# A change to a kernel

A Trainium2 kernel in Tile. Each change is traced through the code before it is run; then its result is given, and at the end why.

## The inputs

From the reference program:

~~~python
D_MODEL = 1024
BATCH = 1
SEQ = 512
DEPTH = 2
N_MIXERS = 3
N_SSD_LAYERS = (DEPTH + 2) // N_MIXERS
N_S5_LAYERS = (DEPTH + 1) // N_MIXERS
N_DSA_LAYERS = DEPTH // N_MIXERS
NORM_EPS = 1e-6
FFN_DIM = 2816
SSD_INNER = 2 * D_MODEL
SSD_HEAD_DIM = 64
SSD_HEADS = SSD_INNER // SSD_HEAD_DIM
SSD_GROUPS = 8
SSD_HEADS_PER_GROUP = SSD_HEADS // SSD_GROUPS
SSD_STATE = 128
SSD_CONV = 4
SSD_CONV_DIM = SSD_INNER + 2 * SSD_GROUPS * SSD_STATE
SSD_PROJ = SSD_INNER + SSD_CONV_DIM + SSD_HEADS
SCAN_CHUNK_MAX = 256
S5_GROUP_WIDTH = 16
S5_GROUPS = D_MODEL // S5_GROUP_WIDTH
S5_STATE = 64
ATTN_HEADS = 16
ATTN_HEAD_DIM = D_MODEL // ATTN_HEADS
IDX_HEADS = 8
IDX_DIM = 64
TOPK_MAX = 256
QUERY_BLOCK = 128
ROPE_THETA = 10000.0
DSA_Q = ATTN_HEADS * ATTN_HEAD_DIM
DSA_PROJ = DSA_SPLITS[-1] + IDX_HEADS
kernel_name = "hybrid_ssd_s5_dsa_macaron"
~~~

The reference program's inputs, by name, type and shape:

~~~text
x: float32 [1, 512, 1024]
ffn1_norm: float32 [2, 1024]
ffn1_w_in: float32 [2, 1024, 5632]
ffn1_w_out: float32 [2, 2816, 1024]
mix_norm: float32 [2, 1024]
ffn2_norm: float32 [2, 1024]
ffn2_w_in: float32 [2, 1024, 5632]
ffn2_w_out: float32 [2, 2816, 1024]
ssd_in_proj: float32 [1, 1024, 6176]
ssd_conv_w: float32 [1, 4, 4096]
ssd_conv_b: float32 [1, 4096]
ssd_dt_bias: float32 [1, 32]
ssd_a_log: float32 [1, 32]
ssd_d: float32 [1, 32]
ssd_gate_norm: float32 [1, 2048]
ssd_out_proj: float32 [1, 2048, 1024]
s5_b_re: float32 [1, 64, 64, 16]
s5_b_im: float32 [1, 64, 64, 16]
s5_c_re: float32 [1, 64, 16, 64]
s5_c_im: float32 [1, 64, 16, 64]
s5_lam_re: float32 [1, 64, 64]
s5_lam_im: float32 [1, 64, 64]
s5_log_step: float32 [1, 64]
s5_d: float32 [1, 1024]
s5_glu_w: float32 [1, 1024, 2048]
s5_glu_b: float32 [1, 2048]
dsa_in_proj: float32 [0, 1024, 1736]
dsa_out_proj: float32 [0, 1024, 1024]
final_norm: float32 [1024]
~~~

## The kernel

This version passes the check below. Parts that the changes do not touch are left out, as marked.

~~~python
import math
from contextlib import ExitStack
import concourse.bass as bass
import concourse.tile as tile
from concourse import mybir
from concourse.masks import make_identity
from concourse._compat import with_exitstack
F32 = mybir.dt.float32
F32R = mybir.dt.float32r
I32 = mybir.dt.int32
AF = mybir.ActivationFunctionType
OP = mybir.AluOpType
AX = mybir.AxisListType
T = 512
D = 1024
KD = 8
FF = 2816
FT = 22
# ... lines 19 to 22 left out
MAN = {mybir.EngineType.PE}
STAGES = ["f1_0", "ssd", "f2_0", "f1_1", "s5", "f2_1"]
@with_exitstack
def trunk_kernel(ctx, tc, x, ffn1_norm, ffn1_w_in, ffn1_w_out, mix_norm, ffn2_norm, ffn2_w_in, ffn2_w_out,
# ... lines 27 to 30 left out
    V, S, G, PE = nc.vector, nc.scalar, nc.gpsimd, nc.tensor
    const = ctx.enter_context(tc.tile_pool(name="const", bufs=1))
    wpool = ctx.enter_context(tc.tile_pool(name="wpool", bufs=3))
    hpool = ctx.enter_context(tc.tile_pool(name="hpool", bufs=8))
    work = ctx.enter_context(tc.tile_pool(name="work", bufs=2))
    psum = ctx.enter_context(tc.tile_pool(name="psum", bufs=4, space=bass.MemoryType.PSUM))
    dram = ctx.enter_context(tc.tile_pool(name="dram", bufs=1, space=bass.MemoryType.DRAM))
    def mm_ps():
        return psum.tile([128, 512], F32, tag="mm", name="mm", bufs=4)
    def aux_ps():
        return psum.tile([128, 512], F32, tag="aux", name="aux", bufs=4)
    def paced(dst, src):
        tc.keep_in_program_order(nc.sync.dma_start(dst, src))
    def rows_ap(src, r0, n, w=128):
        return bass.AP(tensor=src.tensor, offset=src.offset + r0 * w, ap=[[w, n], [1, w]])
# ... lines 46 to 56 left out
    xT = [const.tile([128, T], F32, name=f"xT{d}") for d in range(KD)]
    pre_es, xin_es = ExitStack(), ExitStack()
    pre = pre_es.enter_context(tc.tile_pool(name="pre0", bufs=2))
    xin = xin_es.enter_context(tc.tile_pool(name="xin", bufs=1))
    xt4 = xin.tile([128, 4, D], F32, name="xt4")
    def x_in(j, eng):
        js = slice(j * 256, j * 256 + 256)
        tc.keep_in_program_order(eng.dma_start(xt4[:, :, js], x[0].rearrange("(t p) d -> p t d", p=128)[:, :, js]))
    vrow = [xin.tile([n, 128], F32, name=f"vrow{i}") for i, n in enumerate((104, 128, 18, 16))]
    cols = [const.tile([128, v.shape[0]], F32, name=f"cols{i}") for i, v in enumerate(vrow)]
    C = {"f1": (3, 0), "cw": (1, 0), "sd": (2, 0), "dtb": (2, 16), "al": (2, 17)}
    def cols_of(i):
        n = vrow[i].shape[0]
        p = aux_ps()
        PE.transpose(p[:, :n], vrow[i], ident[0:n, 0:n])
# ... lines 72 to 76 left out
    for nm, src, n in (("mix", mix_norm, 16), ("f2", ffn2_norm, 16), ("fin", final_norm, 8),
                       ("gn", ssd_gate_norm, 16), ("cb", ssd_conv_b, 32), ("gb", s5_glu_b, 16)):
        G.dma_start(vrow[0][r:r + n], rows_ap(src, 0, n))
        C[nm] = (0, r)
        r += n
    G.dma_start(vrow[1], rows_ap(ssd_conv_w, 0, 128))
    sdr = xin.tile([16, 2], F32, name="sdr")
    G.dma_start(sdr, rows_ap(ssd_d, 0, 16, 2))
    for i, src in enumerate((ssd_dt_bias, ssd_a_log)):
        G.dma_start(vrow[2][16 + i:17 + i].rearrange("a (q h) -> a q h", q=4),
                    bass.AP(tensor=src.tensor, offset=src.offset, ap=[[32, 1], [0, 4], [1, 32]]))
# ... lines 88 to 91 left out
    def col(nm, j=0, n=1):
        i, r0 = C[nm]
        return cols[i][:, r0 + j:r0 + j + n]
    def both(*fs):
        return lambda: [f() for f in fs]
    def newton_rsqrt(ps4, n, scale):
        v = work.tile([128, 16], F32, name="nw_v")[:, :n]
        hv = work.tile([128, 16], F32, name="nw_h")[:, :n]
        y = work.tile([128, 16], F32, name="nw_y")[:, :n]
        a = work.tile([128, 16], F32, name="nw_a")[:, :n]
        V.tensor_scalar(v, ps4, scale, EPS, op0=OP.mult, op1=OP.add)
        V.tensor_scalar(hv, v, -0.5, None, op0=OP.mult)
        V.tensor_scalar(a.bitcast(I32), v.bitcast(I32), 1, None, op0=OP.logical_shift_right)
        V.tensor_scalar(y.bitcast(I32), a.bitcast(I32), -1, 0x5f3759df, op0=OP.mult, op1=OP.add)
        for _ in range(3):
# ... lines 107 to 110 left out
    def compact_sum(accs, p=None, first=True, last=True):
        p = p or aux_ps()
        for i, acc in enumerate(accs):
            for c in range(4):
                for q in range(4):
                    PE.matmul(p[q * 32:(q + 1) * 32, c:c + 1], acc[:, c * 128 + q * 32:c * 128 + q * 32 + 32],
                              ones[:, 0:1], start=first and i == 0 and c == 0, stop=last and i == len(accs) - 1,
                              skip_group_check=True)
        return p
    def bcast_rows(y4):
        p = aux_ps()
        for c in range(4):
            PE.transpose(p[:, c * 128:(c + 1) * 128], y4[:, c:c + 1].to_broadcast([128, 128]), ident)
        return p
    class Prep:
        def __init__(self, kind, gain, sink=None):
            self.kind, self.gain, self.sink = kind, gain, sink
            self.H, self.L = [None] * KD, [None] * KD
            self.acc = None
            self.later = []
        def square(self, d):
            sq = work.tile([128, T], F32, name="sq")
            S.activation(sq, xT[d], AF.Square)
            if d == 0:
                self.acc = work.tile([128, T], F32, name="acc", bufs=1)
                V.tensor_copy(self.acc, sq)
            elif d < KD - 1:
                V.tensor_tensor(self.acc, self.acc, sq, op=OP.add)
            else:
                self.sq = sq
        def take(self, d):
            g = col(self.gain[0], self.gain[1] + d)
            if self.kind == "hilo":
                h = hpool.tile([128, T], F32R, name="hH")
                S.activation(h, xT[d], AF.Copy, scale=g)
                lo = hpool.tile([128, T], F32R, name="hL")
                V.scalar_tensor_tensor(lo, xT[d], g, h.bitcast(F32), op0=OP.mult, op1=OP.subtract)
                self.H[d], self.L[d] = h, lo
                self.square(d)
            else:
                self.square(d)
                self.later.append(self.sink(d, g))
        def sums(self):
            self.ps = compact_sum([self.acc, self.sq])
        def flush(self):
            while self.later:
                self.later.pop(0)()
# ... lines 158 to 164 stand in the diff
        i = (eng or nc.sync).dma_start(st, src.rearrange("(k p) c -> p k c", p=128))
        return st, i
    def load_w(src, kt, eng=None):
        return split_w(fetch_w(src, kt, eng)[0], kt)
    def split_w(st, kt):
        hi = wpool.tile([128, KD, 128], F32R, name="whi", bufs=3)[:, :kt]
        S.copy(hi, st)
        lo = wpool.tile([128, KD, 128], F32R, name="wlo", bufs=3)[:, :kt]
        V.tensor_tensor(lo, st, hi.bitcast(F32), op=OP.subtract)
        return hi, lo
    def proj(ps, w, H, L, first=True, last=True):
        hi, lo = w
        n = len(H)
        for k in range(n):
            PE.matmul(ps, hi[:, k], H[k], start=first and k == 0, stop=False)
            PE.matmul(ps, hi[:, k], L[k], start=False, stop=False)
            PE.matmul(ps, lo[:, k], H[k], start=False, stop=last and k == n - 1)
    def ffn(pr, w_in, w_out, nxt, fill=(), ready=(), done=(), pad=0):
        fill, ready, done = list(fill), list(ready), list(done)
        def pop():
            if fill:
                fill.pop(0)()
        with tc.tile_pool(name="ffn", bufs=2) as fp:
            if pad:
                fp.tile([128, pad // 4], F32, name="pad", bufs=1)
            for a, b in PARTS:
                AH, AL = [], []
                for f in range(a, b):
                    if done:
                        pg, pu = done.pop(0)
                    else:
                        pg, pu = mm_ps(), mm_ps()
                        wg = ready.pop(0) if ready else load_w(w_in[:, f * 128:(f + 1) * 128], KD)
                        proj(pg, wg, pr.H, pr.L)
                        if f == 0:
                            pr.sums()
                        wu = ready.pop(0) if ready else load_w(w_in[:, FF + f * 128:FF + (f + 1) * 128], KD)
                        proj(pu, wu, pr.H, pr.L)
                        if f == 0:
                            pr.finish()
                    gt = fp.tile([128, T], F32, name="gt")
                    V.tensor_tensor(gt, pg, pr.rbc, op=OP.mult)
                    S.activation(gt, gt, AF.Silu)
                    up = fp.tile([128, T], F32, name="up")
                    V.tensor_tensor(up, pu, pr.rbc, op=OP.mult)
                    V.tensor_tensor(up, up, gt, op=OP.mult)
                    ah = fp.tile([128, T], F32R, name="ah", bufs=8)
                    S.copy(ah, up)
                    al = fp.tile([128, T], F32R, name="al", bufs=8)
                    V.tensor_tensor(al, up, ah.bitcast(F32), op=OP.subtract)
                    AH.append(ah)
                    AL.append(al)
                    pop()
                for d in range(KD):
                    po = mm_ps()
                    proj(po, load_w(w_out[a * 128:b * 128, d * 128:(d + 1) * 128], b - a), AH, AL)
                    V.scalar_tensor_tensor(xT[d], po, 0.5, xT[d], op0=OP.mult, op1=OP.add)
                    if b == FT:
                        nxt.flush()
                        nxt.take(d)
                    pop()
            while fill:
                fill.pop(0)()
        nxt.flush()
# ... lines 229 to 234 stand in the diff
            sc = es.enter_context(tc.tile_pool(name="ssdc", bufs=1))
            sp = es.enter_context(tc.tile_pool(name="ssd", bufs=2))
            sp.tile([128, 24], F32, name="pad", bufs=1)
            def dec2():
                m = sp.tile([128, 2, T], F32, name="dec")
                return m[:, 0], m[:, 1]
            wd = wpool.tile([128, KD, 128], F32, name="wst", bufs=4)
            nc.sync.dma_start(wd[:, :, 0:32], w_in[:, 6144:6176].rearrange("(k p) c -> p k c", p=128))
            for q in range(1, 4):
                G.tensor_copy(wd[:, :, q * 32:(q + 1) * 32], wd[:, :, 0:32])
            pd = mm_ps()
            proj(pd, split_w(wd, KD), pr.H, pr.L)
            pr.sums()
            pf = mm_ps()
            proj(pf, load_w(w_in[:, 4096:4224], KD), pr.H, pr.L)
            pr.finish()
            v = sp.tile([128, T], F32, name="y")
            V.tensor_tensor(v, pd, pr.rbc, op=OP.mult)
            V.tensor_scalar(v, v, col("dtb"), None, op0=OP.add)
            ax, ex = dec2()
            V.scalar_tensor_tensor(ax, v, -1.0, v, op0=OP.mult, op1=OP.max)
            S.activation(ex, ax, AF.Exp, scale=-1.0)
            w1 = sp.tile([128, T], F32, name="cv")
            V.tensor_scalar(w1, ex, 1.0, None, op0=OP.add)
            ln = sp.tile([128, T], F32, name="y")
            S.activation(ln, w1, AF.Ln)
            rw, dt = dec2()
            S.activation(rw, ln, AF.Exp, scale=-1.0)
            V.scalar_tensor_tensor(w1, w1, -1.0, ex, op0=OP.add, op1=OP.subtract)
            V.tensor_tensor(w1, w1, rw, op=OP.mult)
            V.scalar_tensor_tensor(dt, v, 0.0, ln, op0=OP.max, op1=OP.add)
            V.tensor_tensor(dt, dt, w1, op=OP.subtract)
            acol = sc.tile([128, 1], F32, name="acol")
            S.activation(acol, col("al"), AF.Exp)
            V.tensor_scalar(acol, acol, -1.0, None, op0=OP.mult)
# ... lines 270 to 291 left out
            def cs_rows(dst, h, parts):
                n = dst.shape[-1]
                G.dma_start(dst, bass.AP(tensor=d_cs.tensor, offset=d_cs.offset + h * T + T - n,
                                         ap=[[0, parts]] + [[T, k] for k in dst.shape[1:-1]] + [[1, n]]))
# ... lines 296 to 299 left out
            def dt_tok():
                ptk = aux_ps()
                for c in range(4):
                    PE.transpose(ptk[:, c * 128:(c + 1) * 128], pack[:, c * 128:(c + 1) * 128], ident)
                V.tensor_copy(tok.rearrange("p a b -> p (a b)"), ptk)
                pds = aux_ps()
                PE.matmul(pds[:, :128], ones[0:32], dd.rearrange("p a b -> p (a b)"), start=True, stop=True)
                V.tensor_copy(decS.rearrange("p a b -> p (a b)"), pds[:, :128])
            def conv(ct):
                c0 = 2048 + ct * 128
                p = pf
                if ct != 16:
                    p = mm_ps()
                    proj(p, load_w(w_in[:, c0:c0 + 128], KD), pr.H, pr.L)
                raws.append(raws.pop(0))
                raw = raws[0]
                V.tensor_tensor(raw[:, 4:], p, pr.rbc, op=OP.mult)
                cv = sp.tile([128, T], F32, name="cv")
                S.activation(cv, raw[:, 1:T + 1], AF.Copy, scale=col("cw", ct))
                for j in range(1, 4):
                    V.scalar_tensor_tensor(cv, raw[:, 1 + j:T + 1 + j], col("cw", j * 32 + ct), cv, op0=OP.mult,
                                           op1=OP.add)
                return cv
            def silu(cv, ct, nm):
                o = sp.tile([128, T], F32, name=nm)
                S.activation(o, cv, AF.Silu, bias=col("cb", ct))
                return o
            raws = [sc.tile([128, T + 4], F32, name=f"raw{i}") for i in range(2)]
            for raw in raws:
# ... lines 329 to 331 left out
            def pop():
                if pend:
                    pend.pop(0)()
            def out_rows(a, b, last=False):
                for d in range(KD):
                    po = mm_ps()
                    proj(po, load_w(w_out[a * 128:b * 128, d * 128:(d + 1) * 128], b - a), YH[a:b], YL[a:b])
                    V.tensor_tensor(xT[d], po, xT[d], op=OP.add)
                    if last:
                        nxt.take(d)
                    pop()
            def gate(ct, nm):
                p = mm_ps()
                proj(p, load_w(w_in[:, ct * 128:(ct + 1) * 128], KD), pr.H, pr.L)
                z = sp.tile([128, T], F32, name="cv")
                V.tensor_tensor(z, p, pr.rbc, op=OP.mult)
                sz = sp.tile([128, T], F32, name=nm)
                S.activation(sz, z, AF.Silu)
                return sz
            def scan(g, BT, CT, XS, SZ):
                st = {}
                def head():
                    pcb = aux_ps()
                    for c in range(4):
                        s = slice(c * 128, (c + 1) * 128)
                        PE.matmul(pcb[:, s], BT[:, s], CT[:, s], start=True, stop=True)
                    st["cb"] = sp.tile([128, T], F32, name="cb", bufs=1)
                    S.copy(st["cb"], pcb)
                    dtx = sp.tile([128, 4, 256], F32, name="dtx", bufs=1)
                    wx = sp.tile([128, 3, 256], F32, name="wx", bufs=1)
                    for c2 in range(2):
                        px = aux_ps()
                        for c in range(2):
                            for e in range(2):
                                PE.transpose(px[:, c * 256 + e * 128:c * 256 + e * 128 + 128],
                                             XS[e][:, (2 * c2 + c) * 128:(2 * c2 + c + 1) * 128], ident)
                        pv = px.rearrange("p (c h k) -> p c h k", c=2, h=4)
                        for dst, o in ((wx, 64), (dtx, 0)):
                            n = min(2, dst.shape[1] - 2 * c2)
                            V.tensor_tensor(dst[:, 2 * c2:2 * c2 + n].rearrange("p c (h k) -> p c h k", h=4), pv[:, :n],
                                            tok[:, 2 * c2:2 * c2 + n, o + 4 * g:o + 4 * g + 4][:, :, :, None]
                                            .to_broadcast([128, n, 4, 64]), op=OP.mult)
                    pbt = aux_ps()
                    for c in range(3):
                        s = slice(c * 128, (c + 1) * 128)
                        PE.transpose(pbt[:, s], BT[:, s], ident)
                    btok = sp.tile([128, 384], F32, name="btok", bufs=1)
                    S.copy(btok, pbt[:, :384])
                    st["dtx"], st["wx"], st["bt"] = dtx, wx, btok
                def states():
                    SS = [None] * 4
                    pst = [aux_ps() for _ in range(2)]
# ... lines 384 to 422 left out
                def outp(e):
# ... lines 424 to 431 left out
                    for c in range(4):
                        for hh in range(2):
                            s = slice(c * 128, (c + 1) * 128)
                            k0 = (2 * e + hh) * 64
# ... lines 436 to 457 left out
                def sums():
                    with tc.high_priority(4000):
                        norm()
# ... lines 461 to 464 left out
            fin = []
            for g in range(NG):
                BT = silu(conv(16 + g), 16 + g, "BT")
                pop()
                CT = silu(conv(24 + g), 24 + g, "CT")
                pop()
                XS, SZ = [], []
# ... lines 472 to 480 left out
                head, pend, last = scan(g, BT, CT, XS, SZ)
# ... lines 482 to 485 left out
                fin = [last]
# ... lines 487 to 493 left out
    s5 = {}
    def s5_setup(pp, part):
        if part == 0:
            s5["H"] = dram.tile([128, 64, 128], F32, name="d_H")
            s5["P"] = dram.tile([128, 64, 256], F32, name="d_P")
            s5["t"] = [dram.tile([128, 2, 8, 64], F32, name=f"d_t{i}") for i in range(8)]
            s5["dT"] = const.tile([16, 64], F32, name="p_dT")
        d_H, d_P, d_t = s5["H"], s5["P"], s5["t"]
        st = {}
        def sm(nm, n=64):
# ... lines 504 to 525 left out
            G.dma_start(st["step"], bass.AP(tensor=s5_log_step.tensor, offset=s5_log_step.offset,
                                               ap=[[0, 128], [1, 64]]))
# ... lines 528 to 579 left out
        def lam():
            lr, li, step = st["lr"], st["li"], st["step"]
            expf(step, step)
            yield
            a, th, n, s, sh, c = sm("a"), sm("th"), sm("n"), sm("s"), sm("sh"), sm("c")
# ... lines 585 to 650 left out
            for nm, e in (("ER", ER), ("EI", EI)):
                st[nm] = pp.tile([128, 64, 8], F32, name="p_r" + nm, bufs=1)
# ... lines 653 to 657 left out
            s5["rho"] = const.tile([128, 64], F32, name="rho")
# ... lines 659 to 753 left out
        def save(names):
            for nm in names:
                s5[nm] = dram.tile(list(st[nm].shape), F32, name="d_" + nm)
# ... lines 757 to 780 left out
    def s5_sink(d, g):
        hp = s5["up"].tile([128, 8, 64], F32, name="s5u")
        S.activation(hp.rearrange("p q k -> p k q"), xT[d].rearrange("p (k q) -> p k q", q=8), AF.Copy, scale=g)
        if "u" not in s5:
            s5["u"] = [dram.tile([128, 8, 64], F32, name=f"d_u{i}") for i in range(KD)]
# ... lines 786 to 790 left out
    def in_ops(i):
        if i not in s5_in:
            sp = s5["op"]
            U = sp.tile([128, 8, 64], F32, name="U", bufs=4)
            H = sp.tile([128, 8, 128], F32, name="opH", bufs=2)
            nc.sync.dma_start(H, s5["H"][:, gs8(i)])
            nc.sync.dma_start(U, s5["u"][i].rearrange("(g c) q k -> (c q) g k", c=16))
            tb = sp.tile([128, 2, 8, 64], F32, name="tb", bufs=3)
            nc.sync.dma_start(tb, s5["t"][i])
            s5_in[i] = U, H, tb
        return s5_in[i]
    def out_ops(i, h):
        if (i, h) not in s5_out:
            P_ = s5["op"].tile([128, 4, 256], F32, name="opP", bufs=5)
            nc.sync.dma_start(P_, s5["P"][:, i * 8 + h * 4:i * 8 + h * 4 + 4])
# ... lines 806 to 809 left out
    def glu_cols(j):
        c0 = (j % 2) * D + (j // 2) * 128
        return s5_glu_w[0, :, c0:c0 + 128]
    def res_w(j):
        st = wpool.tile([128, KD, 128], F32, name="wst", bufs=4)
        nc.sync.dma_start(st, glu_cols(j).rearrange("(k p) c -> p k c", p=128))
        hi = [hpool.tile([128, 4, 128], F32R, tag="hH", name="hH") for _ in range(2)]
        lo = [hpool.tile([128, 4, 128], F32R, tag="hL", name="hL") for _ in range(2)]
        for i in range(2):
            S.copy(hi[i], st[:, 4 * i:4 * i + 4])
            V.tensor_tensor(lo[i], st[:, 4 * i:4 * i + 4], hi[i].bitcast(F32), op=OP.subtract)
        res[j] = (hi, lo)
    def s5_stage(pr, nxt):
        with ExitStack() as es:
            sp = es.enter_context(tc.tile_pool(name="s5", bufs=2))
            rm = s5["op"].tile([128, 4, 16], F32, name="rm", bufs=1)
            V.tensor_tensor(rm, kmask[:, None, :].to_broadcast([128, 4, 16]),
                            pr.y4[:, :, None].to_broadcast([128, 4, 16]), op=OP.mult)
            p = aux_ps()
            PE.matmul(p[:, 0:64], qsel, rm.rearrange("p a b -> p (a b)"), start=True, stop=True)
            rL = s5["op"].tile([128, 64], F32, name="rL", bufs=1)
            V.tensor_copy(rL, p[:, 0:64])
            GH, GL = [None] * KD, [None] * KD
            def scan(i):
                U, W, tb = in_ops(i)
                V.tensor_tensor(U, U, rL[:, None, :].to_broadcast([128, 8, 64]), op=OP.mult)
                rh = sp.tile([128, 8, 64], F32, name="rh", bufs=1)
                G.memset(rh[:, :, 0:1], 0.0)
                G.tensor_copy(rh[:, :, 1:], s5["rho"][:, gs8(i)][:, :, None].to_broadcast([128, 8, 63]))
                pb = aux_ps()
                for g in range(8):
                    s = slice(g * 64, g * 64 + 64)
                    for hf in range(2):
                        m = slice(hf * 64, hf * 64 + 64)
                        PE.matmul(pb[m, s], W[:, g, m], U[:, g], start=True, stop=True)
                z1 = sp.tile([128, T], F32, name="z1", bufs=1)
                z2 = sp.tile([128, 8, 64], F32, name="z2")
                S.copy(fl(z2)[0:64], pb[64:128])
                S.copy(fl(z2)[64:128], pb[0:64])
# ... lines 849 to 855 left out
                G.memset(v1[:, :, 0:1], 0.0)
                S.copy(v2[0:64, :, 1:64], z[64:128, :, 0:63])
                S.copy(v2[64:128, :, 1:64], z[0:64, :, 0:63])
                V.tensor_tensor(v1[:, :, 1:64], z[:, :, 0:63], tb[:, 0, :, 0:63], op=OP.mult)
                V.tensor_tensor(v2[:, :, 1:64], v2[:, :, 1:64], tb[:, 1, :, 0:63], op=OP.mult)
                V.tensor_tensor(v1[:, :, 1:64], v1[:, :, 1:64], v2[:, :, 1:64], op=OP.subtract)
                return U, v1
            def mix(i, ins, gy):
                for h in range(2):
                    py = aux_ps()
                    for w, first in ((128, True), (0, False)):
                        for g in range(4):
                            for e in range(2):
                                PE.matmul(py[e * 64:e * 64 + 64, g * 128:g * 128 + 128], ins[e][0 if first else 1][:, h * 4 + g],
                                          out_ops(i + e, h)[:, g, w:w + 128], start=first and g == 0,
                                          stop=not first and g == 3, skip_group_check=True)
                    S.activation(gy[:, :, h * 4:h * 4 + 4].rearrange("p q g c -> p g q c"),
                                 py.rearrange("p (g q c) -> p g q c", g=4, q=8), AF.Gelu_apprx_tanh)
            def channels(i, gy):
# ... lines 875 to 877 left out
                for h in range(2):
                    pt = aux_ps()
                    for q in range(4):
                        PE.transpose(pt[:, q * 128:q * 128 + 128], gy[:, h * 4 + q].rearrange("p g c -> p (g c)"), ident)
                    pv = pt.rearrange("p (q e k) -> p q e k", q=4, e=2)
                    for e in range(2):
                        gh, gl = [t_[i + e][:, h * 256:h * 256 + 256].rearrange("p (q k) -> p q k", q=4) for t_ in (GH, GL)]
                        S.copy(gh, pv[:, :, e])
                        V.tensor_tensor(gl, pv[:, :, e], gh.bitcast(F32), op=OP.subtract)
            rps = [mm_ps() for _ in range(2 * NR)]
            def glu_k(i):
                for j in range(2 * NR):
                    hi, lo = res[j]
                    proj(rps[j], (hi[i // 4][:, i % 4:i % 4 + 1], lo[i // 4][:, i % 4:i % 4 + 1]), GH[i:i + 1],
                         GL[i:i + 1], first=i == 0, last=i == KD - 1)
            def glu_out(d, pv, pg):
                sg = sp.tile([128, T], F32, tag="z2", name="sg")
                S.activation(sg, pg, AF.Sigmoid, bias=col("gb", 8 + d))
                V.scalar_tensor_tensor(sg, pv, col("gb", d), sg, op0=OP.add, op1=OP.mult)
                xv = xT[d].rearrange("p (k q) -> p q k", q=8)
                V.tensor_tensor(xv, xv, sg.rearrange("p (q k) -> p q k", q=8), op=OP.add)
                nxt.take(d)
            ins = {}
            for i in range(0, KD + 2, 2):
                if i < KD:
# ... lines 903 to 905 left out
                    mix(i - 2, ins[i - 2], gy)
                if i >= 4:
                    glu_k(i - 4)
                    glu_k(i - 3)
                if i:
                    channels(i - 2, gy)
            p0, w0 = aux_ps(), load_w(glu_cols(2 * NR), KD, eng=G)
            n0 = KD - 2
            proj(p0, [w_[:, :n0] for w_ in w0], GH[:n0], GL[:n0], last=False)
            for i in (KD - 2, KD - 1):
                glu_k(i)
            proj(p0, [w_[:, n0:] for w_ in w0], GH[n0:], GL[n0:], first=False)
            for d in range(NR):
                glu_out(d, rps[2 * d], rps[2 * d + 1])
            for d in range(NR, KD):
                pp = []
                for j in (2 * d, 2 * d + 1):
                    if j == 2 * NR:
                        pp.append(p0)
                        continue
                    pp.append(aux_ps() if d in (2, 3) else mm_ps())
                    proj(pp[-1], load_w(glu_cols(j), KD, eng=G), GH, GL)
                glu_out(d, *pp)
    fin = {}
    def fin_sink(d, g):
        if "o" not in fin:
            fin["o"] = fin["p"].tile([128, 4, D], F32, name="fo", bufs=1)
        xg = fin["p"].tile([128, T], F32, name="xg")
        S.activation(xg, xT[d], AF.Copy, scale=g)
        def rows():
            p = aux_ps()
            for t in range(4):
                PE.transpose(p[:, t * 128:(t + 1) * 128], xg[:, t * 128:(t + 1) * 128], ident)
            V.tensor_copy(fin["o"][:, :, d * 128:(d + 1) * 128], p.rearrange("p (t c) -> p t c", t=4))
        return rows
# ... lines 941 to 947 stand in the diff
        if st == "s5":
            s5["op"] = op_es.enter_context(tc.tile_pool(name="s5op", bufs=2))
            s5["up"] = up_es.enter_context(tc.tile_pool(name="s5u", bufs=2))
            return Prep("s5", ("mix", 8), s5_sink)
        L = int(st[-1])
        return Prep("hilo", (st[:2], 8 * L))
    stages = list(STAGES)
    stages.append(None)
    prep = prep_for(stages[0])
    pre0 = s5_setup(pre, 0)
    wq = []
    def first_w(j, eng):
        c0 = (j % 2) * FF + (j // 2) * 128
        st_, ins = fetch_w(ffn1_w_in[0][:, c0:c0 + 128], KD, eng)
        tc.keep_in_program_order(ins)
        wq.append(st_)
    first_w(0, nc.sync)
    x_in(1, nc.sync)
    first_w(1, nc.sync)
    x_in(2, nc.sync)
    x_in(3, nc.sync)
    first_w(2, nc.sync)
    first_w(3, nc.sync)
    done = [(mm_ps(), mm_ps()) for _ in range(2)]
    with tc.manual_schedule(engines={mybir.EngineType.Activation, mybir.EngineType.DVE, mybir.EngineType.PE}):
        xps, w = {}, {}
        def turn(d):
            xps[d] = aux_ps()
            for t in range(4):
                PE.transpose(xps[d][:, t * 128:(t + 1) * 128], xt4[:, t, d * 128:(d + 1) * 128], ident)
        def split_x(d):
            p, g = xps[d], col(prep.gain[0], prep.gain[1] + d)
            prep.H[d] = hpool.tile([128, T], F32R, name="hH")
            S.activation(prep.H[d], p, AF.Copy, scale=g)
            prep.L[d] = hpool.tile([128, T], F32R, name="hL")
            V.scalar_tensor_tensor(prep.L[d], p, g, prep.H[d].bitcast(F32), op0=OP.mult, op1=OP.subtract)
        def part(i, j, k, n=1):
            proj(done[i][j], [w_[:, k:k + n] for w_ in w[2 * i + j]], prep.H[k:k + n], prep.L[k:k + n], first=k == 0,
                 last=k + n == KD)
        S.activation(warm, ones[:, 0:1], AF.Copy, scale=ones[:, 0:1])
        cols_of(3)
        def keep_x(d):
            if d % 2:
                S.copy(xT[d], xps[d])
            else:
                V.tensor_copy(xT[d], xps[d])
# ... lines 994 to 999 left out
        w[0] = split_w(wq[0], KD)
# ... lines 1001 to 1005 left out
        part(0, 0, 0, 2)
        w[1] = split_w(wq[1], KD)
        part(0, 0, 2, 2)
# ... lines 1009 to 1011 left out
        part(0, 1, 0, 4)
# ... lines 1013 to 1015 left out
        w[2] = split_w(wq[2], KD)
        part(0, 0, 4, 2)
        part(0, 1, 4, 2)
        part(0, 0, 6, 2)
        for d in range(KD - 1):
            prep.square(d)
        w[3] = split_w(wq[3], KD)
        part(0, 1, 6, 2)
        part(1, 0, 0, KD)
        prep.square(KD - 1)
        prep.sums()
        part(1, 1, 0, 4)
        prep.finish()
        part(1, 1, 4, 4)
        first_w(4, nc.sync)
        ready = [split_w(wq[4], KD)]
        late_cols()
    xin_es.close()
    ffns = [s for s in stages[:-1] if s[0] == "f"]
    s5_pre = []
    if "s5" in stages:
        before = [s for s in stages[:stages.index("s5")] if s[0] == "f"]
        s5_pre = before[-3:-1]
    for i, s in enumerate(stages[:-1]):
        pr, prep = prep, prep_for(stages[i + 1])
        nxt = prep
        if s == "ssd":
            with tc.manual_schedule(engines=MAN):
                ssd(pr, nxt)
        elif s == "s5":
            with tc.manual_schedule(engines=MAN):
                s5_stage(pr, nxt)
            op_es.close()
        else:
            L = int(s[-1])
            wi, wo = (ffn1_w_in, ffn1_w_out) if s[:2] == "f1" else (ffn2_w_in, ffn2_w_out)
            if s in s5_pre[:1]:
                ffn(pr, wi[L], wo[L], nxt, fill=pre0, ready=ready, done=done, pad=224)
                pre_es.close()
            elif s in s5_pre:
                with tc.tile_pool(name="pre1", bufs=2) as pp:
                    ffn(pr, wi[L], wo[L], nxt, fill=s5_setup(pp, 1))
            elif stages[i + 1] == "s5":
                fill = [lambda: None] * 46
                for j in range(2):
                    for h in range(2):
                        fill[24 + 4 * h + 2 * j] = lambda j=j, h=h: out_ops(j, h)
                for j in range(2):
                    fill[40 + 2 * j] = lambda j=j: in_ops(j)
                fill[44] = lambda: out_ops(2, 0)
                for j in range(2 * NR):
                    fill[39 + 2 * j] = lambda j=j: res_w(j)
# ... lines 1068 to 1074 stand in the diff
        else:
            S.activation(fin["o"][:, t], fin["o"][:, t], AF.Copy, scale=prep.y4[:, t:t + 1])
        (nc.sync, nc.scalar)[t % 2].dma_start(out[0, t * 128:(t + 1) * 128, :], fin["o"][:, t])
_INS = ["x", "ffn1_norm", "ffn1_w_in", "ffn1_w_out", "mix_norm", "ffn2_norm", "ffn2_w_in", "ffn2_w_out",
        "ssd_in_proj", "ssd_conv_w", "ssd_conv_b", "ssd_dt_bias", "ssd_a_log", "ssd_d", "ssd_gate_norm",
        "ssd_out_proj", "s5_b_re", "s5_b_im", "s5_c_re", "s5_c_im", "s5_lam_re", "s5_lam_im", "s5_log_step", "s5_d",
        "s5_glu_w", "s5_glu_b", "final_norm"]
_OUTS = [((1, 512, 1024), "float32")]
def kernel(**inputs):
    import numpy as _np
    import concourse.bacc as _bacc
    import concourse.tile as _tile
    from concourse import mybir as _mybir
    from concourse.bass_utils import run_bass_kernel_spmd as _run
    nc = _bacc.Bacc("TRN2", target_bir_lowering=False, num_devices=1)
    arrays, args = {}, []
    for name in _INS:
        a = _np.ascontiguousarray(inputs[name])
        arrays[f"in_{name}_dram"] = a
        args.append(nc.dram_tensor(f"in_{name}_dram", a.shape, _mybir.dt.from_np(a.dtype), kind="ExternalInput").ap())
    for i, (shape, dtype) in enumerate(_OUTS):
        dt = _mybir.dt.from_np(_np.dtype(dtype))
        args.append(nc.dram_tensor(f"out_{i}_dram", shape, dt, kind="ExternalOutput").ap())
    with _tile.TileContext(nc, schedule_with_timeline_sim=True) as tc:
        trunk_kernel(tc, *args)
    r = _run(nc, [arrays], core_ids=[0])
    return r.results[0]["out_0_dram"]
~~~

## The check

Each version is built for the chip and then run in the instruction-level simulator with its race detector on. The run must end, and the outputs must be finite and agree with the reference within bounds. A version can fail by a data race, a semaphore race, a deadlock, NaN or inf, wrong values, a read of memory that it has not written, or a refusal by the build. The simulator fills memory that was never written with NaN and refuses most reads of bytes that still belong to an earlier tile. Tile gives a tile its slot at its first write; tiles of one tag take their slots in the order in which the code first writes them, while other ready work may be reordered; a deadlock over slots is found when the kernel is built.

## Change 1, to the kernel above

~~~diff
--- before.py
+++ after.py
@@ -158,7 +158,7 @@
         def finish(self):
             self.y4 = newton_rsqrt(self.ps[:, 0:4], 4, 1.0 / D)
             if self.kind == "hilo":
-                self.rbc = work.tile([128, T], F32, name="rbc")
+                self.rbc = work.tile([128, T], F32, name="rbc", bufs=1)
                 S.copy(self.rbc, bcast_rows(self.y4))
     def fetch_w(src, kt, eng=None):
         st = wpool.tile([128, KD, 128], F32, name="wst", bufs=4)[:, :kt]
@@ -229,6 +229,289 @@
         if nxt.kind != "hilo":
             nxt.sums()
             nxt.finish()
+    def accumulate(dst, src):
+        G.dma_start(dst, src, accum_op=OP.add)
+    ALL = {mybir.EngineType.PE, mybir.EngineType.Activation, mybir.EngineType.DVE, mybir.EngineType.Pool,
+           mybir.EngineType.SP}
+    def ffn7(pr, w_in, w_out, nxt, parts, fill=(), late=None):
+        fill = list(fill)
+        c0, c1 = slice(0, 256), slice(256, 512)
+        items, at = [], {}
+        def add(key, src, kt):
+            at[key] = len(items)
+            items.append((src, kt))
+        for p, (a, b) in enumerate(parts):
+            for f in range(a, b):
+                add(("g", f), w_in[:, f * 128:(f + 1) * 128], KD)
+                if p == 0:
+                    add(("u", f), w_in[:, FF + f * 128:FF + (f + 1) * 128], KD)
+            for d in range(KD):
+                add((p, d), w_out[a * 128:b * 128, d * 128:(d + 1) * 128], b - a)
+        raws, whole = [], {}
+        def fetch_to(j):
+            while len(raws) < min(j + 1, len(items)):
+                raws.append(fetch_w(*items[len(raws)])[0])
+        def split(j):
+            if j < len(items) and j not in whole:
+                fetch_to(j)
+                whole[j] = split_w(raws[j], items[j][1])
+        sevens = list(range(parts[0][1], FT))
+        es = ExitStack()
+        fp = es.enter_context(tc.tile_pool(name="ffn7", bufs=max(b - a for a, b in parts)))
+        es7 = ExitStack()
+        sv = es7.enter_context(tc.tile_pool(name="seven", bufs=2, side="right"))
+        TH, TL = [None] * 4, [None] * 4
+        def pop():
+            if fill:
+                fill.pop(0)()
+        def build(k):
+            st = {}
+            g0, g1 = col(pr.gain[0], pr.gain[1] + k), col(pr.gain[0], pr.gain[1] + k + 4)
+            def parts_of_u():
+                n = st["n"] = sv.tile([128, 4, 256], F32, tag="ut", name="tn", bufs=3)
+                for i, c in ((1, c0), (0, c1)):
+                    V.scalar_tensor_tensor(n[:, i], xT[k][:, c], g0, pr.rbc[:, c], op0=OP.mult, op1=OP.mult)
+            def parts_of_v():
+                n = st["n"]
+                t = st["t"] = sv.tile([128, 4, 256], F32, tag="ut", name="tt", bufs=3)
+                V.scalar_tensor_tensor(n[:, 2:4].rearrange("p j c -> p (j c)"), xT[k + 4], g1, pr.rbc, op0=OP.mult,
+                                       op1=OP.mult)
+                V.tensor_tensor(t[:, 1], n[:, 1], n[:, 0], op=OP.subtract)
+            def sums():
+                n, t = st["n"], st["t"]
+                V.tensor_tensor(t[:, 3], n[:, 3], n[:, 0], op=OP.subtract)
+                V.scalar_tensor_tensor(t[:, 2], t[:, 1], -1.0, n[:, 3], op0=OP.mult, op1=OP.subtract)
+                V.scalar_tensor_tensor(t[:, 0], t[:, 2], -1.0, n[:, 2], op0=OP.mult, op1=OP.subtract)
+            def halves(j0, j1, src):
+                if TH[k] is None:
+                    TH[k] = sv.tile([128, 7, 256], F32R, name="th", bufs=4)
+                    TL[k] = sv.tile([128, 7, 256], F32R, name="tl", bufs=4)
+                S.copy(TH[k][:, j0:j1], src)
+                V.tensor_tensor(TL[k][:, j0:j1], src, TH[k][:, j0:j1].bitcast(F32), op=OP.subtract)
+            return [parts_of_u, parts_of_v, sums, lambda: halves(0, 4, st["t"]), lambda: halves(4, 7, st["n"][:, 1:4])]
+        def mul(ps, w, j, first=False):
+            hi, lo = w
+            for k in range(4):
+                mh, ml = TH[k][:, j], TL[k][:, j]
+                PE.matmul(ps[:, c0], hi[:, k], mh, start=first and k == 0, stop=False, skip_group_check=True)
+                PE.matmul(ps[:, c0], hi[:, k], ml, start=False, stop=False, skip_group_check=True)
+                PE.matmul(ps[:, c0], lo[:, k], mh, start=False, stop=k == 3, skip_group_check=True)
+        def gated(up, sign, gt, out):
+            AH, AL = out
+            V.scalar_tensor_tensor(up, up, sign, gt, op0=OP.mult, op1=OP.mult)
+            ah = fp.tile([128, T], F32R, name="ah")
+            S.copy(ah, up)
+            al = fp.tile([128, T], F32R, name="al")
+            V.tensor_tensor(al, up, ah.bitcast(F32), op=OP.subtract)
+            AH.append(ah)
+            AL.append(al)
+        pairs = {}
+        class Pair:
+            def __init__(self, f):
+                self.f, self.W = f, {}
+                j = FF + f * 128
+                self.u = sv.tile([128, KD, 128], F32, tag="ut", name="wu", bufs=3)
+                nc.sync.dma_start(self.u, w_in[:, j:j + 128].rearrange("(k p) c -> p k c", p=128))
+            def four(self, j, src, pool=None):
+                hi = hpool.tile([128, 4, 128], F32R, tag="hH", name="hH") if pool is None else \
+                    pool.tile([128, 4, 128], F32R, name="mh")
+                S.copy(hi, src)
+                lo = hpool.tile([128, 4, 128], F32R, tag="hL", name="hL") if pool is None else \
+                    pool.tile([128, 4, 128], F32R, name="ml")
+                V.tensor_tensor(lo, src, hi.bitcast(F32), op=OP.subtract)
+                self.W[j] = hi, lo
+            def five(self):
+                self.x5 = aux_ps().rearrange("p (k c) -> p k c", k=4)
+                V.tensor_tensor(self.x5, self.u[:, 0:4], self.u[:, 4:8], op=OP.add)
+            def add7(self):
+                fetch_to(at["g", self.f])
+                self.g = raws[at["g", self.f]]
+                accumulate(self.u[:, 0:4], self.g[:, 0:4])
+            def six(self):
+                V.tensor_tensor(self.u[:, 4:8], self.x5, self.g[:, 0:4], op=OP.add)
+            def add3(self):
+                accumulate(self.u[:, 4:8], self.g[:, 4:8])
+            def s5(self):
+                self.four(5, self.x5)
+            def s4(self):
+                self.four(4, self.u[:, 4:8], sv)
+            def s6(self):
+                self.four(6, self.u[:, 4:8])
+            def s7(self):
+                self.four(7, self.u[:, 0:4])
+            def s3(self):
+                self.four(3, self.u[:, 4:8])
+            def s12(self):
+                j = at["g", self.f]
+                split(j)
+                h, lo = whole[j]
+                self.W[1], self.W[2] = (h[:, 0:4], lo[:, 0:4]), (h[:, 4:8], lo[:, 4:8])
+            def acc_u4(self):
+                S.copy(self.up[:, c1], self.A[:, c0])
+            def c22(self):
+                V.tensor_tensor(self.up[:, c1], self.up[:, c1], self.E[:, c0], op=OP.add)
+            def silu0(self):
+                S.activation(self.gt[:, c0], self.gt[:, c0], AF.Silu)
+            def silu1(self):
+                S.activation(self.gt[:, c1], self.A[:, c0], AF.Silu)
+            def c21(self):
+                V.tensor_tensor(self.up[:, c0], self.up[:, c0], self.E[:, c0], op=OP.add)
+        def new_pair():
+            if len(pairs) < len(sevens):
+                f = sevens[len(pairs)]
+                pairs[f] = Pair(f)
+        def iteration(i, prev, more, out):
+            P = pairs[i]
+            N = pairs.get(i + 1) if more else None
+            P.gt, P.up = sv.tile([128, T], F32, name="gt"), sv.tile([128, T], F32, name="up")
+            j = at["g", i]
+            new_pair()
+            fetch_to(j + 3)
+            P.A, P.B = mm_ps(), mm_ps()
+            mul(P.A, P.W[1], 4, first=True)
+            if prev:
+                prev.acc_u4()
+            if N:
+                N.five()
+                N.add7()
+            if prev:
+                prev.c22()
+            split(j + 1)
+            if N:
+                N.s12()
+                N.s5()
+            S.copy(P.gt[:, c0], P.A[:, c0])
+            if prev:
+                mul(prev.A, prev.W[3], 6)
+            if N:
+                N.s4()
+                N.six()
+            if prev:
+                prev.silu0()
+                prev.silu1()
+            P.s3()
+            mul(P.B, P.W[2], 5, first=True)
+            V.tensor_tensor(P.gt[:, c0], P.gt[:, c0], P.B[:, c0], op=OP.add)
+            if prev:
+                mul(prev.E, prev.W[4], 0)
+                prev.c21()
+            mul(P.A, P.W[6], 2)
+            if N:
+                N.s6()
+                N.add3()
+            S.copy(P.up[:, c0], P.A[:, c0])
+            if prev:
+                gated(prev.up, -1.0, prev.gt, out)
+            P.E = aux_ps()
+            mul(P.E, P.W[7], 3, first=True)
+            if N:
+                N.s7()
+            else:
+                split(j + 2)
+            mul(P.A, P.W[5], 1)
+            pop()
+        fetch_to(2)
+        split(0)
+        split(1)
+        with tc.manual_schedule(engines=ALL):
+            todo = []
+            for p, (a, b) in enumerate(parts):
+                out = AH, AL = [], []
+                prev = None
+                for f in range(a, b):
+                    if p:
+                        iteration(f, prev, f + 1 < b, out)
+                        prev = pairs[f]
+                        continue
+                    pg, pu = mm_ps(), mm_ps()
+                    proj(pg, whole[2 * f], pr.H, pr.L)
+                    split(2 * f + 2)
+                    fetch_to(2 * f + 5)
+                    gt, up = sv.tile([128, T], F32, name="gt"), sv.tile([128, T], F32, name="up")
+                    if f == 0:
+                        pr.sums()
+                    else:
+                        for _ in range(2):
+                            todo and todo.pop(0)()
+                        V.tensor_tensor(gt, pg, pr.rbc, op=OP.mult)
+                        S.activation(gt, gt, AF.Silu)
+                    proj(pu, whole[2 * f + 1], pr.H, pr.L)
+                    split(2 * f + 3)
+                    fetch_to(2 * f + 6)
+                    if f == 0:
+                        pr.finish()
+                        V.tensor_tensor(gt, pg, pr.rbc, op=OP.mult)
+                        S.activation(gt, gt, AF.Silu)
+                        for k in range(4):
+                            todo += build(k)
+                    else:
+                        for _ in range(2):
+                            todo and todo.pop(0)()
+                    V.tensor_tensor(up, pu, pr.rbc, op=OP.mult)
+                    gated(up, 1.0, gt, out)
+                    pop()
+                n = b - a
+                last = b == FT
+                pos = []
+                steps = {}
+                if not last:
+                    def step(name):
+                        return lambda: getattr(pairs[b], name)()
+                    if p == 0:
+                        new_pair()
+                        new_pair()
+                    steps = {0: ["five"], 1: ["s5"], 2: ["s4"], 3: ["add7", "six"], 4: ["s6", "add3"], 6: ["s7"],
+                             7: ["s12"]}
+                def part(d, k0, k1):
+                    h, lo = whole[at[p, d]]
+                    proj(pos[d], (h[:, k0:k1], lo[:, k0:k1]), AH[k0:k1], AL[k0:k1], first=k0 == 0, last=k1 == n)
+                for d in range(KD):
+                    j = at[p, d]
+                    pos.append(mm_ps())
+                    outs = [d]
+                    if prev and d == 0:
+                        part(0, 0, n - 1)
+                        prev.acc_u4()
+                        prev.c22()
+                        mul(prev.A, prev.W[3], 6)
+                        prev.silu0()
+                        prev.silu1()
+                        mul(prev.E, prev.W[4], 0)
+                        prev.c21()
+                        gated(prev.up, -1.0, prev.gt, out)
+                        if last:
+                            es7.close()
+                            if late:
+                                late()
+                        outs = []
+                    elif prev and d == 1:
+                        part(1, 0, n - 1)
+                        part(0, n - 1, n)
+                        part(1, n - 1, n)
+                        outs = [0, 1]
+                    else:
+                        part(d, 0, n)
+                    if d < KD - 1 or last:
+                        split(j + 2)
+                    fetch_to(j + 5)
+                    for nm in steps.get(d, ()):
+                        getattr(pairs[b], nm)()
+                    todo and todo.pop(0)()
+                    for e in outs:
+                        V.scalar_tensor_tensor(xT[e], pos[e], 0.5, xT[e], op0=OP.mult, op1=OP.add)
+                        if last:
+                            nxt.flush()
+                            nxt.take(e)
+                        pop()
+                while not last and todo:
+                    todo.pop(0)()
+            while fill:
+                fill.pop(0)()
+            nxt.flush()
+            if nxt.kind != "hilo":
+                nxt.sums()
+                nxt.finish()
+        es.close()
     def ssd(pr, nxt):
         w_in, w_out = ssd_in_proj[0], ssd_out_proj[0]
         with ExitStack() as es:
@@ -941,7 +1224,6 @@
     op_es, up_es = ExitStack(), ExitStack()
     def prep_for(st):
         if st is None:
-            fin["p"] = ctx.enter_context(tc.tile_pool(name="fin", bufs=2))
             return Prep("final", ("fin", 0), fin_sink)
         if st == "ssd":
             return Prep("hilo", ("mix", 0))
@@ -1068,7 +1350,10 @@
                 ffn(pr, wi[L], wo[L], nxt, fill=fill)
                 up_es.close()
             else:
-                ffn(pr, wi[L], wo[L], nxt)
+                def late():
+                    fin["p"] = ctx.enter_context(tc.tile_pool(name="fin", bufs=2, side="right"))
+                with tc.manual_schedule(engines=MAN):
+                    ffn7(pr, wi[L], wo[L], nxt, ((0, 5), (5, 11), (11, 17), (17, 22)), late=late)
     for t in range(4):
         if t % 2:
             V.tensor_scalar(fin["o"][:, t], fin["o"][:, t], prep.y4[:, t:t + 1], None, op0=OP.mult)
~~~

### Trace

1. Hunks in the diff's order.
 - `finish`: tag `rbc` in `work` goes from 2 slots to 1, 2048 B each.
 - `accumulate`, `ALL`, `ffn7`: new. Pool `ffn7` has bufs 6 and holds `ah`, `al`. Pool `seven`, on the right side, holds `ut` (bufs 3, shared by `tn`, `tt`, `wu`), `th` and `tl` (4 each), `gt`, `up`, `mh`, `ml` (2 each). PSUM tags `mm` and `aux` are used, 4 banks each. `hH`, `hL`, `wst`, `whi`, `wlo` are reused.
 - `prep_for(None)` no longer opens pool `fin`.
 - The last `else` calls `ffn7` with parts (0,5), (5,11), (11,17), (17,22) and with `late`, which opens `fin` on the right.

2. Which stages reach the new call? The FFN stages before `s5` are f1_0, f2_0, f1_1, and `before[-3:-1]` is [f1_0, f2_0]. f1_1 has `stages[i + 1] == "s5"`. Only f2_1 reaches `ffn7`, with `nxt.kind == "final"`.

3. `rbc` with one slot. Could the next stage's `finish` need the slot while the old tile is still needed by something behind it? Each stage writes one `rbc`, at its start. The previous stage's readers (`V.tensor_tensor(up, pu, pr.rbc, ...)` and the ssd uses) are all coded earlier and depend on nothing in the new stage. This closes.

4. Space, per partition.
 - `seven`: ut 3·4096 = 12288; th 4·7168 = 28672; tl 28672; gt and up 8192; mh and ml 8192; total 86016.
 - `ffn7`: 12·2048 = 24576.
 - wpool 16384+12288+12288 = 40960; hpool 32768; xT 16384.
 - work: sq 4096, acc 2048, rbc 2048, four nw tags 512; total 8704.
 - Sum: 209408. The Trainium skill's SBUF page gives about 208 KiB usable, so about 3400 remain.
 - Visible small constants: cols about 1088, rho 256, p_dT 256, plus `ident`, `ones`, `qsel` at probably 512 each, `kmask` 64, `warm` 32, giving about 3232. Several of those declarations are left out, so the total cannot be settled; what is printed just fits.

5. Is the seven-product algebra right? Take G0, G1, U0, U1 as K halves, B11, B12 as the top rows at c0, c1, and B21, B22 as the bottom.
 - Code: n[1]=B11, n[0]=B12, n[2]=B21, n[3]=B22; t1=B11−B12, t3=B22−B12, t2=B12−B11−B22, t0=−t2−B21.
 - Weights: W5=U0+U1, W7=U0+G0, W6=U0+U1+G0, W3=W6+G1, W4=U1.
 - These are Winograd's products with A21=−U0, A22=−U1. A ends as P1+P6+P5+P3, the gate at c1. E holds P7 when `c22` reads it, then P7+W4·t0 for `c21`. gt[c0]=P1+P2. The negative up is undone by `gated(prev.up, -1.0, ...)`. The values close.

6. Do the builders read an updated `xT`? `todo += build(k)` for four k gives 20 entries. f=0 pops none; f=1..4 pop 2+2 each, 16 in all: entries 0 to 15. Entry 15 is `parts_of_u` of k=3. Entry 16, `parts_of_v` of k=3, reads xT[7] and runs at d=0 before `V.scalar_tensor_tensor(xT[e], pos[e], ...)`. Entries 17 to 19 read only `n` and `t`. No stale or updated read occurs.

7. Tag `ut`, three slots, in code order of first writes.
 - k=0: n0, t0. k=1: n1, t1. k=2: n2, t2. After entry 14 (`halves(4, 7, ...)` of k=2) both n2 and t2 have had their last read.
 - Entry 15, second pop after `pu` at f=4: `n = st["n"] = sv.tile(..., tag="ut", name="tn", bufs=3)` and its two V writes. n3 is live. Two slots are free or become free from earlier work.
 - The f loop ends. `if p == 0: new_pair() new_pair()` builds Pair(5) and Pair(6). Each runs `self.u = sv.tile(..., tag="ut", name="wu", bufs=3)` and a `nc.sync.dma_start(self.u, ...)`. u5 and u6 take the other two slots.
 - d=0: `five` reads u5, then `todo and todo.pop(0)()` runs entry 16, whose line `t = st["t"] = sv.tile(..., tag="ut", name="tt", bufs=3)` is first written by `V.tensor_tensor(t[:, 1], n[:, 1], n[:, 0], ...)`. That is a fourth tile of the tag.

8. Can any of the three holders be let go before t3's write?
 - n3: still read by entry 17 (`V.tensor_tensor(t[:, 3], n[:, 3], n[:, 0], ...)`) and entry 19 (`halves(4, 7, st["n"][:, 1:4])`). Both follow t3's write on DVE.
 - u5: read by `s4` at d=2, `add7` at d=3, `s7` at d=6, and last by `P.s3()` in iteration 5. The DVE halves of those splits all come after t3's write.
 - u6: first read by `N.five()` in iteration 5, far later.
 Each release needs a DVE instruction coded after the blocked one.

9. Might reordering rescue it? `with tc.manual_schedule(engines=ALL)` names DVE, Activation, PE, Pool and SP, so DVE keeps code order. Tiles of one tag are first written in code order, so u5 and u6 precede t3. If u6's DMA were delayed behind a `wst` fetch, t3 would still come after it. Check that fetch: f=4 calls `fetch_to(14)` with splits done to 11, so `wst` holds 12, 13, 14; nothing there stops u5 and u6. Reading n3 and writing t3 by the same engine does not free n3. The cycle stands: t3 waits for a slot, the slot waits for DVE work behind t3. A first part of six columns would have popped all 20 entries before the pairs; with (0,5) four remain.

10. Remaining places, briefly.
 - `accumulate` is issued from `G`, the SWDGE, which the skill's DMA page requires for accumulation; source and destination are both fp32 SBUF, and the destination names each element once.
 - `fin["p"]` is set by `late` at d=0 of the last part, before the first `nxt.take` at d=1, and `seven` is closed after its last readers in `gated`.
 - PSUM: `P.E` opens with `first=True` and writes only columns c0; each of A, B, E has its own bank, so no group clears another's bits.
 - `five` gives DVE two SBUF inputs starting in the same quadrant and an fp32 PSUM output, which is legal.

11. Weighing. The algebra, DMA legality and PSUM groups hold, and space is tight but not shown to overflow. The `ut` demand of four simultaneously live tiles (n3, u5, u6, t3) over three slots is certain on every schedule. The forecast is a slot deadlock, found at the build, at the first down-projection tile of part 0.

Verdict before the run: it deadlocks (chance of passing: 4 in 100).

### Result

The version deadlocked.

~~~text
DeadlockException: Deadlock detected!
Tile wst_14560 (needed by I-14561, InstDMACopy from kernel.py::165) is waiting for a slot of tag 'wst' (without tag= or offset=, a tile's tag is its name) of pool 'wpool' (bufs=4); all of that tag's slots are held by wst_14424, wst_14465, wst_14502, wst_14530.
Tile tt_14506 (needed by I-14508, InstTensorTensor from kernel.py::279) is waiting for a slot of tag 'ut' of pool 'seven' (bufs=3); all of that tag's slots are held by tn_14469, wu_14478, wu_14480.
If the tiles on a line above must be live at the same time, raise bufs= for their tag or give some of them another tag.
  line 1383, in kernel: with _tile.TileContext(nc, schedule_with_timeline_sim=True) as tc:
~~~

## Trying a fix

Steps 7 to 9 found it: `tt_14506` is t3, and its holders `tn_14469`, `wu_14478`, `wu_14480` are n3, u5, u6. Waiting `wst_14560` follows from stalled DVE splits. The four remaining `todo` entries must precede both pairs; a fourth `ut` slot needs 4096 B against about 3400.

~~~diff
--- before.py
+++ after.py
@@ -459,4 +459,6 @@
                         return lambda: getattr(pairs[b], name)()
                     if p == 0:
+                        while todo:
+                            todo.pop(0)()
                         new_pair()
                         new_pair()
~~~

t3 is now written while only n3 must stay live. u5 takes the third slot, and u6 waits only for reads coded before it. `wst` items 12 to 14 are already fetched, so the SP wait closes no cycle, and space is unchanged. Counts for `mh`, `hH`, `whi` and `mm` in `iteration` also close. A later fault hidden by this one, such as a race around `accumulate`, remains the main risk. Chance of passing: 77 in 100.

The patched version passed the check.

The pass confirms that no slot deadlock or hidden second fault remains for the check; the patched version was not run on a chip. The patch cures the fault but gives up spreading the last four entries over d=0 to 3. "must precede both pairs" is too strong: by the slot count, draining `todo` between the two `new_pair()` calls would also leave three live tiles. That order was not run. No other place needs mending.

## Why change 1 failed

The deciding rule comes from the code and the message: on engines kept in code order, a tile's first write cannot wait for a slot whose holders are released only by later instructions of the same engine.

Before the change there was no `ut` tag and no queue of deferred builds. f2_1 ran the plain `ffn`, whose weights pass through the tags of `wpool`.

On a chip. The build stops while the instructions are being ordered, so no program exists and nothing reaches a chip.

The trace in hindsight. Steps 7 to 9 decided it and hold. Step 3 overstates one point: the s5 stage writes no `rbc`, since `finish` makes it only for kind `hilo`; its conclusion stands.

Recounts agree: 20 queued and 16 popped; `fetch_to(14)` with splits to 11 at f=4; 86016 bytes for `seven` and 209408 in the sum; the algebra of step 5.

Step 4 rested on guessed sizes for left-out constants. The patched version keeps every pool's size and passes, so the doubt about space closes. The pass also closes the doubts of step 10 for the simulator. The trace named no second fault, and none showed. It did not mention the `wst` wait.

To carry over. When a queue of deferred steps shares a slot tag with prefetched tiles on engines kept in code order, count how many steps are left when the prefetch starts. Then count the tiles of that tag that must be live at each next first write, the new one included, and compare the count with `bufs`.
